# A change to a kernel

A Trainium2 kernel in raw Bass. Each change is traced through the code before it is run; then its result is given, and at the end why.

## The inputs

From the reference program:

~~~python
D_MODEL = 1024
BATCH = 1
SEQ = 512
DEPTH = 1
DEC_BATCH = 8
DEC_SEQ = 4
PAST_LEN = 4096
PAGE_SIZE = 128
HEAD_DIM = 64
MIX_WIDTH = D_MODEL
ML_WIDTH = D_MODEL // 4
ML_HEADS = ML_WIDTH // HEAD_DIM
ML_CHUNK = 64
LRU_WIDTH = D_MODEL // 4
LRU_BLOCKS = LRU_WIDTH // HEAD_DIM
LRU_C = 8.0
CONV_W = 4
NSA_WIDTH = MIX_WIDTH - ML_WIDTH - LRU_WIDTH
NSA_HEADS = NSA_WIDTH // HEAD_DIM
NSA_KV_HEADS = 2
NSA_REP = NSA_HEADS // NSA_KV_HEADS
NSA_KV_WIDTH = NSA_KV_HEADS * HEAD_DIM
CMP_BLK = 32
CMP_HID = 2 * HEAD_DIM
SLC_BLK = 64
N_SEL = 16
WINDOW = 512
WIN_QBLK = 128
SEL_QBLK = 128
FORCE_BONUS = 100.0
XA_HEADS = 4
XA_HEAD_DIM = 128
XA_INNER = XA_HEADS * XA_HEAD_DIM
N_MEM = 256
N_GROUPS = 4
EXP_PER_GROUP = 4
N_EXPERTS = N_GROUPS * EXP_PER_GROUP
EXP_FF = 256
TOP_FINE = 2
EPS = 1e-6
NEG = -1e30
IN_NAMES = ('ml_q', 'ml_k', 'ml_v', 'ml_o', 'ml_i', 'ml_f', 'lru_x', 'lru_g', 'nsa_q', 'k_cmp', 'v_cmp', 'k_slc', 'v_slc', 'k_win', 'v_win', 'nsa_gate')
~~~

The reference program's inputs, by name, type and shape:

~~~text
x_prompt: float32 [1, 512, 1024]
x_sample: float32 [8, 4, 1024]
cache_nsa_kv: float32 [1, 320, 128, 4, 2, 64]
state_nsa_win: float32 [1, 8, 512, 2, 2, 64]
state_mlstm_C: float32 [1, 8, 4, 64, 64]
state_mlstm_n: float32 [1, 8, 4, 64]
state_mlstm_m: float32 [1, 8, 4]
state_rglru_h: float32 [1, 8, 256]
state_rglru_conv: float32 [1, 8, 3, 256]
cache_mem_kv: float32 [1, 8, 256, 2, 4, 128]
page_table: int32 [8, 32]
mem_prompt: float32 [1, 256, 1024]
norm_mix: float32 [1, 1024]
w_in: float32 [1, 1024, 2848]
ml_i_bias: float32 [1, 4]
ml_f_bias: float32 [1, 4]
conv_w: float32 [1, 4, 256]
conv_b: float32 [1, 256]
lru_wa: float32 [1, 4, 64, 64]
lru_ba: float32 [1, 256]
lru_wx: float32 [1, 4, 64, 64]
lru_bx: float32 [1, 256]
lru_lambda: float32 [1, 256]
phi_w1: float32 [1, 2, 2048, 128]
phi_b1: float32 [1, 2, 128]
phi_w2: float32 [1, 2, 128, 64]
cmp_pos: float32 [1, 2, 32, 64]
mix_norm: float32 [1, 1024]
w_out: float32 [1, 1024, 1024]
norm_xa: float32 [1, 1024]
norm_mem: float32 [1, 1024]
xa_wq: float32 [1, 1024, 512]
xa_wkv: float32 [1, 1024, 1024]
xa_wo: float32 [1, 512, 1024]
norm_ffn: float32 [1, 1024]
router_gw: float32 [1, 1024, 4]
router_gb: float32 [1, 4]
router_ew: float32 [1, 1024, 16]
router_eb: float32 [1, 16]
exp_w_gate: float32 [1, 16, 1024, 256]
exp_w_up: float32 [1, 16, 1024, 256]
exp_w_down: float32 [1, 16, 256, 1024]
final_norm: float32 [1024]
~~~

## The kernel

This version passes the check below. Parts that the changes do not touch are left out, as marked.

~~~python
from contextlib import ExitStack
import numpy as np
import concourse.bass as bass
from concourse import mybir
F32 = mybir.dt.float32
I32 = mybir.dt.int32
F32R = mybir.dt.float32r
ALU = mybir.AluOpType
ACT = mybir.ActivationFunctionType
AX = mybir.AxisListType.X
P = 128
D = 1024
KT = D // P
TP = 512
NB, ST = 8, 4
# ... lines 16 to 18 left out
HD = 64
# ... lines 20 to 43 left out
for _name, _n in (("ident", P), ("ones", P), ("headones", P), ("causal", P), ("blocked", P), ("eps", 1),
# ... lines 45 to 53 left out
def shape_constants():
# ... lines 55 to 60 left out
    put("ident", np.eye(P))
# ... lines 62 to 131 left out
def build(nc, I, O, K):
    with ExitStack() as ctx:
# ... lines 134 to 136 left out
        bank = [ctx.enter_context(nc.psum_tensor(f"bank{n}", [P, 512], F32)) for n in range(8)]
        gemm_big, gemm_small = bank[0:2], bank[2:4]
        work = bank[4:8]
# ... lines 140 to 148 left out
        ident = const("ident")
# ... lines 150 to 185 left out
        def halves(par, width=NT):
            if width <= TP:
                return [(gemm_big[par][:, 0:width], 0)]
            return [(gemm_big[par][:, 0:HALF], 0), (gemm_small[par][:, 0:HALF], HALF)]
# ... lines 190 to 211 left out
        def act_copy(act, dst, par, n=NT):
            for bank_, at in halves(par, n):
                last = act.activation(dst[:, at:at + bank_.shape[1]], bank_, ACT.Copy)
            return last
        def dve_copy(dve, dst, par, n=NT):
            for bank_, at in halves(par, n):
                last = dve.tensor_copy(dst[:, at:at + bank_.shape[1]], bank_)
            return last
        def dve_add(dve, dst, par):
            for bank_, at in halves(par):
                last = dve.tensor_tensor(dst[:, at:at + HALF], bank_, dst[:, at:at + HALF], ALU.add)
# ... lines 223 to 304 left out
        with ExitStack() as c1:
# ... lines 306 to 316 left out
            with block:
# ... lines 318 to 370 left out
                def _(pe):
                    pe.wait_ge(const_here, 16)
                    n = 0
                    for j, (rows, _, _) in enumerate(tiles):
                        pe.wait_ge(x_here[j % 2], 16 * (j // 2 + 1))
                        for half in range(2):
                            if n >= 2:
                                pe.wait_ge(turned_out, n - 1)
                            for i in range(4):
                                k = 4 * half + i
                                mm = pe.transpose(work[n % 2][:, P * i:P * i + rows],
                                                  xtok[0:rows, j % 2, P * k:P * k + P], ident[0:rows, 0:rows])
# ... lines 383 to 386 left out
                    pe.transpose(work[n % 2][:, 0:V_END], vecs, ident[0:V_END, 0:V_END]).then_inc(turned, 1)
# ... lines 388 to 459 left out
        with nc.Block() as block:
# ... lines 461 to 490 left out
            def _(pe):
                for n, (srcs, rows, _) in enumerate(groups):
                    if n >= 4:
                        pe.wait_ge(tok_copied[n % 2], n // 2 - 1)
                    for i, src in enumerate(srcs):
                        mm = pe.transpose(work[n % 4][0:rows, P * i:P * i + P], src, ident)
# ... lines 497 to 501 left out
                for k in range(2):
                    mm = pe.transpose(work[n % 4][:, 32 * k:32 * k + 32], lru_state[:, P * k:P * k + P],
                                      ident[0:32, 0:32])
# ... lines 505 to 525 left out
        with ExitStack() as c3:
# ... lines 527 to 547 left out
            with nc.Block() as block:
# ... lines 549 to 571 left out
                def _(pe):
# ... lines 573 to 575 left out
                    for k in range(2):
                        for j in range(2):
                            if n >= 2:
                                pe.wait_ge(gates_done, n - 1)
                            pe.matmul(gemm_big[n % 2][:, :], wab[:, j, k, :], xc[:, k, 0:TP], start=True, stop=True)
                            pe.matmul(gemm_small[n % 2][:, 0:TS], wab[:, j, k, :], xc[:, k, TP:NT],
# ... lines 582 to 584 left out
                    for k in range(2):
                        pe.transpose(work[0][0:9, P * k:P * k + P], hl[:, k, :], ident)
                    for k in range(2):
                        mm = pe.transpose(work[1][0:27, P * k:P * k + P], cl[:, k, :], ident)
                    mm.then_inc(last_turned, 1)
                @block.scalar
                def _(act):
# ... lines 592 to 594 left out
                    for k in range(2):
                        for j, (dst, bias) in enumerate(((gr, V_BA), (gi, V_BX))):
                            act.wait_ge(lru_mm, n + 1)
                            act.activation(dst[:, k, 0:TP], gemm_big[n % 2][:, :], ACT.Sigmoid,
                                           bias=vecT[:, bias + k:bias + k + 1])
                            act.activation(dst[:, k, TP:NT], gemm_small[n % 2][:, 0:TS], ACT.Sigmoid,
# ... lines 601 to 688 left out
        def load_phi1(sp, dst, kv, sem_):
            sp.dma_start(dst[:, :, :], I["phi_w1"][0, kv].rearrange("(c p) h -> p c h", p=P)).then_inc(sem_, 16)
        with ExitStack() as c4:
# ... lines 692 to 737 left out
            with nc.Block() as block:
# ... lines 739 to 782 left out
                def _(pe):
                    pe.wait_ge(ml_in, 16 * 12)
                    for h in range(MLH):
                        if h >= 2:
                            pe.wait_ge(c0_out, h - 1)
                        for b in range(NB):
                            mm = pe.transpose(work[h % 2][0:HD, HD * b:HD * b + HD], Cn[0:HD, h, b, :],
                                              ident[0:HD, 0:HD])
                        mm.then_inc(c0_mm, 1)
                    for h in range(MLH):
                        mm = pe.transpose(work[2][0:HD, NB * h:NB * h + NB], n0[:, HD * h:HD * h + HD],
                                          ident[0:NB, 0:NB])
                    mm.then_inc(c0_mm, 1)
                    pe.wait_ge(rows_ready, 2)
                    for q in range(QT + 1):
                        at, n = (P * q, P) if q < QT else (TP, TS)
                        for j, row in enumerate((av, wrow)):
                            mm = pe.transpose(work[3][0:n, 8 * q + 4 * j:8 * q + 4 * j + 4], row[:, at:at + n],
                                              ident[0:MLH, 0:MLH])
# ... lines 802 to 810 left out
                    for h in range(MLH):
                        k, o = h // 2, HD * (h % 2)
                        s_bank = (work[1], gemm_big[0])[h % 2]
# ... lines 814 to 835 left out
                    for n, (h, kt) in enumerate(steps):
# ... lines 837 to 844 left out
                        pe.matmul(gemm_big[0][o:o + HD, P * kt:TP], tok[:, kt, TV + k, o:o + HD], w, **ends)
                        pe.matmul(gemm_big[1][o:o + HD, P * kt:TP], const("ones")[:, 0:HD], w, **ends)\
                            .then_inc(pv_done, 1)
                        if kt == QT - 1:
                            num, den = gemm_small[0][o:o + HD, 0:TS], gemm_small[1][o:o + HD, 0:TS]
# ... lines 850 to 857 left out
                            if o:
# ... lines 859 to 865 left out
                                pe.matmul(gemm_small[0][:, 64:64 + TS], const(f"pair{k}", MLH), emrow[:, TP:NT],
# ... lines 867 to 884 left out
                def _(act):
# ... lines 886 to 918 left out
                    for n, (h, kt) in enumerate(steps):
# ... lines 920 to 928 left out
                        if kt == QT - 1 and h % 2:
# ... lines 930 to 934 left out
                            act.activation(em[:, TP:NT], gemm_small[0][:, 64:64 + TS], ACT.Copy).then_inc(em_out, 1)
                @block.vector
                def _(dve):
# ... lines 938 to 987 left out
                    for h in range(MLH):
                        ins = dve.scalar_tensor_tensor(
                            out=Ws[:, h, :], in0=(work[1], gemm_big[0])[h % 2][0:TS, TS * (h // 2):TS * (h // 2) + TS],
                            scalar=HD ** -0.5, in1=Es[:, h, :], op0=ALU.mult, op1=ALU.mult)
                    ins.then_inc(samp_w, 1)
                    def finish(k):
                        dve.wait_ge(em_out, k + 1)
                        dve.wait_ge(pv_done, 2 * QT * (k + 1))
                        for cols_, big, small in ((slice(0, TP), gemm_big[1], None), (slice(TP, NT), None, gemm_small[1])):
# ... lines 997 to 1002 left out
                        dve.tensor_tensor(yT[:, k, 0:TP], gemm_big[0][:, :], dd[:, 0:TP], ALU.mult)
                        dve.tensor_tensor(yT[:, k, TP:NT], gemm_small[0][:, 0:TS], dd[:, TP:NT], ALU.mult)\
# ... lines 1005 to 1055 left out
        def turn_cmp(pe, raw, dst):
            for j in range(4):
                mm = pe.transpose(dst[:, P * j:P * j + P], raw[:, j, :, :].rearrange("p a d -> p (a d)"), ident)
# ... lines 1059 to 1065 left out
        def load_phi(sp, w1, w2, sem_):
            for kv in range(2):
                if w1[kv] is not None:
                    load_phi1(sp, w1[kv], kv, sem_)
            sp.dma_start(w2[:, 0, 0:HD], I["phi_w2"][0, 0]).then_inc(sem_, 16)
            sp.dma_start(w2[:, 1, HD:P], I["phi_w2"][0, 0]).then_inc(sem_, 16)
            sp.dma_start(w2[:, 2, 0:HD], I["phi_w2"][0, 1]).then_inc(sem_, 16)
# ... lines 1073 to 1077 left out
        with ExitStack() as c5:
# ... lines 1079 to 1091 left out
            with nc.Block() as block:
# ... lines 1093 to 1104 left out
                def _(pe):
                    for j in range(2):
                        turn_cmp(pe, raw[:, j, :, :, :], work[j]).then_inc(z_mm, 1)
                    pe.transpose(work[2][:, 0:32], pos[:, :], ident[0:32, 0:32]).then_inc(z_mm, 1)
# ... lines 1109 to 1176 left out
        with ExitStack() as c6:
# ... lines 1178 to 1193 left out
            with nc.Block() as block:
# ... lines 1195 to 1199 left out
                def _(pe):
# ... lines 1201 to 1211 left out
                    for qt in range(QT):
                        mm = pe.transpose(work[2][:, P * qt:P * qt + P],
                                          sc[:, qt, :, :, :].rearrange("p g r n -> p (g r n)"), ident)
# ... lines 1215 to 1223 left out
                    def values(n):
                        r, br, qt, g = steps6[n]
                        y = gemm_big[r % 2]
# ... lines 1227 to 1241 left out
                    for n, (r, br, qt, g) in enumerate(steps6):
# ... lines 1243 to 1248 left out
                        for kt in range(qt + 1):
                            mm = pe.transpose(gemm_small[n % 2][:, P * kt:P * kt + P], Pb[:, n % 4, P * kt:P * kt + P],
                                              ident)
# ... lines 1252 to 1256 left out
                def _(act):
# ... lines 1258 to 1265 left out
                    for n, (r, br, qt, g) in enumerate(steps6):
# ... lines 1267 to 1272 left out
                        act.activation(PT[:, n % 2, 0:L], gemm_small[n % 2][:, 0:L], ACT.Copy).then_inc(pt_out, 1)
                        if n % PER_R == 0 and n:
                            act.wait_ge(pv_mm, n)
                            act.activation(yT[:, 4 + r - 1, 0:TP], gemm_big[(r - 1) % 2][:, :], ACT.Copy)\
                                .then_inc(y_out, 1)
                    act.wait_ge(pv_mm, len(steps6))
                    act.activation(yT[:, 7, 0:TP], gemm_big[1][:, :], ACT.Copy).then_inc(y_out, 1)
# ... lines 1280 to 1335 left out
        with ExitStack() as c7:
# ... lines 1337 to 1344 left out
            sn = t7("sn", [R, 2, TS])
            rawc = t7("rawc", [P, CT // 2, 2, 2, P])
            kv = t7("kv", [P, CT, 2, 2, P])
            rw = t7("rw", [P, 4, 2, P])
            ZT = t7("ZTs", [P, 2, 16, G, NCB])
            hid = t7("hids", [P, 2, G, NCB])
            kc = t7("kcs", [P, NCB])
            vc = t7("vcs", [NCB, P])
            KTb = t7("KTb", [P, 2, 512])
            PTs, PT0 = t7("PTs", [P, 2, 8 * R]), t7("PT0", [P, 3 * R])
            pn = t7("pn", [R, NCB])
            sel = t7("sel", [R, 4, 65])
            top8 = t7("top8", [R, 2, 8])
            bnb = stdt[0:R, NB * NPB:NB * NPB + 1]
            st = t7("st", [R, 18])
            Os = t7("Os", [R, P])
            rawc2 = ring[:, :, :, :].rearrange("p u k n -> p (u k n)").rearrange("p (j a c n) -> p j a c n", a=2, c=2, n=P)
            c7_const, s_w2z, s_w2 = sem("past_here"), sem("w2s_zero"), sem("phis_here")
            rawc_here = [sem(f"rawc_here{j}") for j in range(CT)]
            raw0_here = [sem(f"raw0_here{j}") for j in range(CT // 2)]
            kv_here = [sem(f"kv_here{j}") for j in range(CT // 2)]
            rw_here = sem("rw_here")
            z_mm, h_mm, h_ready, kc_mm, kc_out = (sem(f"s_{n}") for n in ("z_mm", "h_mm", "h", "kc_mm", "kc_out"))
            z_out = [sem(f"s_z_out{n}") for n in ("a", "v")]
            cs_mm, pn_exp, pn_sub, pn_ready, imp_mm, imp_out = (
                sem(f"s_{n}") for n in ("cs_mm", "pn_exp", "pn_sub", "pn", "imp_mm", "imp_out"))
            kt_mm, kt_out, sl_mm, sl_out = (
                sem(f"s_{n}") for n in ("kt_mm", "kt_out", "sl_mm", "sl_out"))
            m_ready, e_ready, pt_mm, pt_out, o_mm, o_ready, ot_mm, chain7 = (
                sem(f"s_{n}") for n in ("m", "e", "pt_mm", "pt_out", "o_mm", "o", "ot_mm", "chain"))
            NKT = CT // 2 + 1
# ... lines 1376 to 1382 stand in the diff
            cache = I["cache_nsa_kv"][0].rearrange("n (p a) c g d -> n p a c (g d)", a=2)
            def page_numbers(eng_type, b, j):
                _, page = nc.values_load_multi_w_load_instructions(
                    pages[0:1, bass.ds(b * NPB + 2 * j, 16)], engines=[eng_type],
                    min_val=0,
                    max_val=I["cache_nsa_kv"].shape[1] - 1)
                return page
            def page_half(eng, dst, page, half, kinds):
                return eng.dma_start(dst[64 * half:64 * half + 64, :, :, :].rearrange("p a c n -> p a (c n)"),
                                    cache[bass.ds(page, 1), :, :, kinds, :].rearrange(
                                        "n p a c m -> p (n a) (c m)"))
            def raw_slot(j):
                return rawc[:, j, :, :, :] if j < CT // 2 else rawc2[:, j - CT // 2, :, :, :]
            def load_raw(eng, kind, here, b, tiles, turned):
                for j in tiles:
                    if j % 8 == 0:
                        page = page_numbers(kind, b, j)
                    if turned is not None:
                        eng.wait_ge(z_mm, turned + (j + 1))
                        eng.wait_ge(pg_here, 16)
                    for half in range(2):
                        page_half(eng, raw_slot(j), page[2 * (j % 8) + half], half, slice(0, 2)).then_inc(here(j), 16)
            early, late = range(CT // 2), range(CT // 2, CT)
            SP, POOL = mybir.EngineType.SP, mybir.EngineType.Pool
            COPIER = [0, 1, 0, 0, 1, 0, 0, 1, 0, 1, 0, 0, 1, 0, 1, 0]
            def probs(n):
                if n == 0:
                    return [(pn[:, :], vc[:, :], 0, P), (sn[:, 1, :], vnew[:, 1, :], 2, TS), (sn[:, 0, :], vnew[:, 0, :], 1, TS)]
                if n == 1:
                    return [(sw[:, P * i:P * i + P], rw[:, i, 1, :], 2, P) for i in range(4)]
                return [(ss[:, 256 * j + a:256 * j + 256:2], kv[:, j, a, 1, :], 1, P)
                        for j in range(4 * n - 8, 4 * n - 4) for a in range(2)]
# ... lines 1415 to 1420 stand in the diff
            def copy_z(copy, eng, b, tiles, who):
                for j in tiles:
                    if COPIER[j] != who:
                        continue
                    eng.wait_ge(z_mm, b * CT + (j + 1))
# ... lines 1426 to 1432 stand in the diff
                @block.sync
                def _(sp):
                    sp.dma_start(past[:, :], K["past"]).then_inc(c7_const, 16)
                    sp.wait_ge(s_w2z, 1)
                    load_phi(sp, w1, w2, s_w2)
                    sp.wait_ge(pg_here, 16)
                    def load_kv(b):
                        sp.wait_ge(o_mm, b * NPT_ + 2)
                        sp.dma_start(rw[:, :, :, :], I["state_nsa_win"][0, bass.ds(b, 1)].rearrange(
                            "b (c p) v g d -> p (b c) v (g d)", p=P)).then_inc(rw_here, 16)
                        for j in range(CT):
                            if j % 8 == 0:
                                page = page_numbers(SP, b, j)
                            sp.wait_ge(o_mm, b * NPT_ + (3 + j // 4))
                            for half in range(2):
                                page_half(sp, kv[:, j, :, :, :], page[2 * (j % 8) + half], half, slice(2, 4)).then_inc(kv_here[j // 2], 16)
                    load_raw(sp, SP, lambda j: raw0_here[j - CT // 2], 0, late, None)
                    with sp.Fori(0, NB) as b:
                        load_kv(b)
                @block.gpsimd
                def _(pool):
                    pool.memset(w2[:, :, :], 0.0).then_inc(s_w2z, 1)
                    pool.wait_ge(pg_here, 16)
                    load_raw(pool, POOL, lambda j: rawc_here[j], 0, early, None)
                    load_raw(pool, POOL, lambda j: rawc_here[j], 1, early, 0)
                    with pool.Fori(0, NB - 2) as b:
                        load_raw(pool, POOL, lambda j: rawc_here[j], b + 1, late, b * CT)
                        load_raw(pool, POOL, lambda j: rawc_here[j], b + 2, early, b * CT + CT)
                    load_raw(pool, POOL, lambda j: rawc_here[j], NB - 1, late, (NB - 2) * CT)
                @block.tensor
                def _(pe):
                    pe.wait_ge(s_w2, 80)
                    def turn_raw(b, tiles):
                        for j in tiles:
                            if j in early:
                                pe.wait_ge(rawc_here[j], b * 32 + 32)
                            elif b == 0:
                                pe.wait_ge(raw0_here[j - CT // 2], 32)
                            else:
                                pe.wait_ge(rawc_here[j], b * 32)
# ... lines 1473 to 1479 stand in the diff
                            pe.wait_ge(z_out[who], b * COPIER.count(who) + COPIER.count(who))
                        hidden(pe, w1, ZT, NCB, work[2]).then_inc(h_mm, 1)
                    def compressed_keys(b):
                        pe.wait_ge(h_ready, b + 1)
                        if b:
                            pe.wait_ge(sl_out, b * NKT)
                        for g in range(G):
                            pe.matmul(gemm_big[0][:, 0:NCB], w2[:, g, :], hid[:, 0, g, :], start=(g == 0), stop=(g == 1))
                        for g in range(G):
                            mm = pe.matmul(gemm_big[0][:, P + HD * g:P + HD * g + HD], hid[:, 1, g, :], w2[:, 2, 0:HD],
                                           start=True, stop=True)
                        mm.then_inc(kc_mm, 1)
                    def compressed_scores(b):
                        pe.wait_ge(kc_out, b + 1)
                        pe.matmul(gemm_big[1][0:R, 0:NCB], QB[:, b, :], kc[:, :], start=True, stop=True)
                        for i, new in enumerate((ksn, kwn)):
                            mm = pe.matmul(gemm_big[1][0:R, P * (2 + i):P * (2 + i) + TS], QB[:, b, :], new[:, :],
                                           start=True, stop=True)
                        mm.then_inc(cs_mm, 1)
                    def importance(b):
                        pe.wait_ge(pn_ready, b + 1)
                        pe.matmul(gemm_big[1][0:R, P:2 * P], const("grp", R), pn[:, :], start=True, stop=True)\
                            .then_inc(imp_mm, 1)
                    def keys(b, n):
                        if n < CT // 2:
                            pe.wait_ge(kv_here[n], b * 64 + 64)
                        else:
                            pe.wait_ge(rw_here, b * 16 + 16)
                        if n >= 2:
# ... lines 1509 to 1514 stand in the diff
                        mm.then_inc(kt_mm, 1)
                    def scores(b, n):
                        pe.wait_ge(kt_out, b * NKT + n + 1)
                        if n >= 2:
                            pe.wait_ge(sl_out, b * NKT + n - 1)
                        elif n == 0:
                            pe.wait_ge(imp_out, b + 1)
                        pe.matmul(gemm_big[n % 2][0:R, :], QB[:, b, :], KTb[:, n % 2, :],
                                  start=True, stop=True).then_inc(sl_mm, 1)
                    def turn(b, n):
                        if n == 2:
                            pe.wait_ge(e_ready, b * 2 + 2)
                            settled_pe(pe)
                        for i, (src, _, _, m) in enumerate(probs(n)):
                            mm = pe.transpose(work[n % 2][0:m, R * i:R * i + R], src, ident[0:R, 0:R])
                        mm.then_inc(pt_mm, 1)
                    def values(b, n):
                        pe.wait_ge(pt_out, b * NPT_ + n + 1)
                        for i, (_, val, br, m) in enumerate(probs(n)):
                            if (n, i) == (0, 2):
                                continue
                            left = PT0[0:m, R * i:R * i + R] if n == 0 else PTs[0:m, n % 2, R * i:R * i + R]
                            if (n, i) == (2, 0):
                                _, new, _, rows = probs(0)[2]
                                pe.matmul(o_at(1), PT0[0:rows, 2 * R:3 * R], new, start=True, stop=False)
                            mm = pe.matmul(o_at(br), left, val, start=(n == 0),
                                           stop=(n, i) in ((0, 0), (1, 3), (NPT_ - 1, 7)))
                        mm.then_inc(o_mm, 1)
                    def turn_out(b):
                        pe.wait_ge(o_ready, b + 1)
                        settled_pe(pe, bank_=work[2])
                        pe.transpose(work[3][:, 3 * P:3 * P + R], Os[:, :], ident[0:R, 0:R]).then_inc(ot_mm, 1)
# ... lines 1547 to 1553 stand in the diff
                    importance(0)
                    for b in range(NB):
                        more = b + 1 < NB
                        for n in range(NKT):
                            if 1 <= n and n + 1 < NKT:
                                keys(b, n + 1)
                            scores(b, n)
# ... lines 1561 to 1567 stand in the diff
                            copied(pe, b + 1, CT - 1)
                        pe.wait_ge(e_ready, b * 2 + 1)
                        settled_pe(pe)
                        turn(b, 0)
                        turn(b, 1)
                        values(b, 0)
                        turn(b, 2)
                        values(b, 1)
                        if more:
                            compressed_keys(b + 1)
                        turn(b, 3)
# ... lines 1579 to 1586 stand in the diff
                        values(b, 4)
                        if more:
                            keys(b + 1, 0)
                        values(b, 5)
                        if more:
                            keys(b + 1, 1)
                    turn_out(NB - 1)
                @block.scalar
                def _(act):
                    def copy(dst, src):
                        return act.activation(dst, src, ACT.Copy)
                    def compressed(b):
                        act.wait_ge(h_mm, b + 1)
                        for kv_ in range(2):
                            ins = act.activation(hid[:, kv_, :, :].rearrange("p g n -> p (g n)"),
                                                 work[2][:, 256 * kv_:256 * kv_ + 256], ACT.Gelu_apprx_tanh,
                                                 bias=hb[:, kv_:kv_ + 1])
                        ins.then_inc(h_ready, 1)
                        act.wait_ge(kc_mm, b + 1)
                        act.activation(kc[:, :], gemm_big[0][:, 0:NCB], ACT.Copy)
                        if b:
                            act.wait_ge(o_mm, b * NPT_ + 1)
                        act.activation(vc[:, :], gemm_big[0][:, P:2 * P], ACT.Copy).then_inc(kc_out, 1)
                        act.wait_ge(pn_sub, b + 1)
                        act.activation(pn[:, :], pn[:, :], ACT.Exp, bias=st[:, 1:2], accum_out=st[:, 2:3])\
                            .then_inc(pn_exp, 1)
                    def keys_out(b, n):
                        act.wait_ge(kt_mm, b * NKT + n + 1)
                        if n >= 2:
                            act.wait_ge(sl_mm, b * NKT + n - 1)
                        elif b:
                            act.wait_ge(sl_mm, b * NKT)
                        if n < CT // 2:
                            dst = KTb[:, n % 2, :].rearrange("q (j p a) -> q j a p", j=2, a=2)
                            src = gemm_small[n % 2][:, :].rearrange("q (j a p) -> q j a p", j=2, a=2)
                        else:
# ... lines 1623 to 1628 stand in the diff
                    for b in range(NB):
# ... lines 1630 to 1636 stand in the diff
                        act.activation(sw[:, :], sw[:, :], ACT.Exp, bias=st[:, 7:8], accum_out=st[:, 8:9])
                        act.activation(sn[:, 1, :], sn[:, 1, :], ACT.Exp, bias=st[:, 7:8], accum_out=st[:, 9:10])
                        act.wait_ge(m_ready, b * 2 + 2)
                        act.activation(sn[:, 0, :], sn[:, 0, :], ACT.Exp, bias=st[:, 4:5], accum_out=st[:, 6:7])\
                            .then_inc(e_ready, 1)
                        act.activation(ss[:, :], ss[:, :], ACT.Exp, bias=st[:, 4:5], accum_out=st[:, 5:6])\
# ... lines 1643 to 1648 stand in the diff
                def _(dve):
                    c = Chain(dve, chain7)
                    def compressed_scores(b):
                        dve.wait_ge(cs_mm, b + 1)
                        if b:
                            dve.wait_ge(pt_mm, b * NPT_ - NPT_ + 1)
                        settled(dve)
                        c.step(dve.tensor_tensor_reduce(pn[:, :], gemm_big[1][0:R, 0:NCB], const("bcmp", R), 1.0, -3e38,
                                                        ALU.add, ALU.max, st[:, 0:1]))
                        dve.tensor_scalar(st[:, 1:2], st[:, 0:1], -1.0, None, ALU.mult).then_inc(pn_sub, 1)
                        settled(dve)
                        for i in range(2):
                            ins = dve.tensor_tensor_reduce(
                                sn[:, i, :], gemm_big[1][0:R, P * (2 + i):P * (2 + i) + TS],
                                const("bnew", R)[:, TS * b:TS * b + TS], 1.0, -3e38, ALU.add, ALU.max,
                                st[:, 10 + i:11 + i])
                        c.step(ins)
                    def normalize(b):
                        dve.wait_ge(pn_exp, b + 1)
                        c.step(dve.reciprocal(st[:, 3:4], st[:, 2:3]))
                        dve.tensor_scalar(pn[:, :], pn[:, :], st[:, 3:4], None, ALU.mult).then_inc(pn_ready, 1)
                    def select(b):
                        dve.wait_ge(imp_mm, b + 1)
                        two = gemm_big[1][0:R, P:2 * P].rearrange("p (n a) -> p n a", a=2)
                        c.step(dve.tensor_copy(sel[:, 3, 0:64], two[:, :, 1]))
                        dve.tensor_tensor(sel[:, 0, 0:64], two[:, :, 0], sel[:, 3, 0:64], ALU.add).then_inc(imp_out, 1)
                        dve.wait_ge(imp_out, b + 1)
                        c.step(dve.memset(sel[:, 0, 64:65], 0.0))
                        c.step(dve.tensor_tensor(sel[:, 0, :], sel[:, 0, :], const("bonus", R), ALU.add))
                    def select_top(i):
# ... lines 1679 to 1690 left out
                    def scores_out(b, n):
# ... lines 1692 to 1698 left out
                        dve.tensor_tensor(dst, gemm_big[n % 2][0:R, :], table, ALU.add).then_inc(sl_out, 1)
                    def turned(b, n):
                        dve.wait_ge(pt_mm, b * NPT_ + n + 1)
                        if n == 0:
                            if b:
                                dve.wait_ge(o_mm, b * NPT_ + 3)
                            dve.tensor_copy(PT0[:, 0:R], work[0][:, 0:R])
                            dve.tensor_copy(PT0[0:TS, R:3 * R], work[0][0:TS, R:3 * R]).then_inc(pt_out, 1)
                        else:
                            k = R * len(probs(n))
                            if b or n >= 3:
                                dve.wait_ge(o_mm, (b + 1) * NPT_ + n - 1)
                            dve.tensor_copy(PTs[:, n % 2, 0:k], work[n % 2][:, 0:k]).then_inc(pt_out, 1)
                    def scales(b):
                        dve.wait_ge(e_ready, b * 2 + 2)
                        c.step(dve.tensor_tensor(st[:, 5:6], st[:, 5:6], st[:, 6:7], ALU.add))
                        c.step(dve.tensor_tensor(st[:, 8:9], st[:, 8:9], st[:, 9:10], ALU.add))
                        c.step(dve.reciprocal(st[:, 5:6], st[:, 5:6]))
                        c.step(dve.reciprocal(st[:, 8:9], st[:, 8:9]))
                        c.step(dve.tensor_tensor(st[:, 5:6], st[:, 5:6], gq[:, b, 1:2], ALU.mult))
                        c.step(dve.tensor_tensor(st[:, 8:9], st[:, 8:9], gq[:, b, 2:3], ALU.mult))
                    def merge(b):
                        dve.wait_ge(o_mm, b * NPT_ + 2 * NPT_)
                        c.step(dve.tensor_scalar(Os[:, :], o_at(0), gq[:, b, 0:1], None, ALU.mult))
                        c.step(dve.scalar_tensor_tensor(out=Os[:, :], in0=o_at(1), scalar=st[:, 5:6],
                                                        in1=Os[:, :], op0=ALU.mult, op1=ALU.add))
                        dve.scalar_tensor_tensor(out=Os[:, :], in0=o_at(2), scalar=st[:, 8:9],
                                                 in1=Os[:, :], op0=ALU.mult, op1=ALU.add).then_inc(o_ready, 1)
                    def place(b):
                        dve.wait_ge(ot_mm, b + 1)
                        for g in range(G):
                            rows = slice(HD * g, HD * g + HD)
                            dve.tensor_copy(
# ... lines 1732 to 1737 stand in the diff
                    select_top(0)
                    select_top(1)
                    select_mask()
                    dve.wait_ge(c7_const, 16)
                    for b in range(NB):
                        more = b + 1 < NB
                        for n in range(NKT):
                            scores_out(b, n)
                            if n == 1 and b:
                                place(b - 1)
                            if n == 4:
# ... lines 1749 to 1755 stand in the diff
                        dve.tensor_scalar(st[:, 7:8], st[:, 12:13], -1.0, None, ALU.mult).then_inc(m_ready, 1)
                        masked(1)
                        c.step(dve.tensor_tensor(st[:, 13:14], st[:, 16:17], st[:, 17:18], ALU.max))
                        c.step(dve.tensor_tensor(st[:, 13:14], st[:, 13:14], st[:, 10:11], ALU.max))
                        dve.tensor_scalar(st[:, 4:5], st[:, 13:14], -1.0, None, ALU.mult).then_inc(m_ready, 1)
                        scales(b)
                        turned(b, 0)
                        turned(b, 1)
                        turned(b, 2)
                        if more:
# ... lines 1766 to 1771 stand in the diff
                        if more:
                            select(b + 1)
                            select_top(0)
                            select_top(1)
                            select_mask()
                        merge(b)
                    place(NB - 1)
        sem.end_part()
        def tile_of(x, it, u):
            return x[:, bass.ds(it * RING + u, 1), :].rearrange("p a n -> p (a n)")
        NR, NQ = 4 + NE, QT + 1
        rb = ctx.enter_context(nc.sbuf_tensor("rb", [P, NR], F32))
        with ExitStack() as c8:
            nparts = [c8.enter_context(nc.sbuf_tensor(n, [P, KT, NT], F32R)) for n in ("n_high", "n_low")]
            wparts = [c8.enter_context(nc.sbuf_tensor(n, [P, 2, KT, P], F32R)) for n in ("w8_high", "w8_low")]
            rw_ = c8.enter_context(nc.sbuf_tensor("rw_", [P, KT, NR], F32))
            rparts = [c8.enter_context(nc.sbuf_tensor(n, [P, KT, NR], F32R)) for n in ("r_high", "r_low")]
            r_here, rw_high, rw_split, lt_mm, lt_out = (sem(n) for n in ("r_here", "rw_high", "rw_split", "lt_mm", "lt_out"))
            lgT = stdt[0:NR, :]
            cross = c8.enter_context(ExitStack())
            nT = cross.enter_context(nc.sbuf_tensor("nT", [P, KT, NT], F32))
            qx = cross.enter_context(nc.sbuf_tensor("qx", [P, XH, NT], F32))
            ox = yT[:, 0:XH, :]
            heads = cross.enter_context(nc.sbuf_tensor("heads", [P, KT * 16 + D], F32))
            hstd = stdt[0:16, :]
            heads_here = sem("heads_here")
            hsq, hss, hsd, hinv, hspread, y_norm = (
                sem(f"head_{n}") for n in ("sq", "sum", "std", "inv", "spread", "norm"))
            with nc.Block() as block:
                @block.sync
# ... lines 1802 to 1892 left out
            with ExitStack() as c9:
# ... lines 1894 to 1918 left out
                with nc.Block() as block:
# ... lines 1920 to 1931 left out
                    def _(pe):
                        for i in range(2):
                            for h in (2 * i, 2 * i + 1):
                                for c in range(2):
                                    mm = pe.transpose(work[i][:, NM * (h % 2) + P * c:NM * (h % 2) + P * c + P],
                                                      memtok[:, c, P * h:P * h + P], ident)
# ... lines 1938 to 1945 left out
                        def values(n):
# ... lines 1947 to 1950 left out
                            for c in range(2):
                                mm = pe.matmul(gemm_big[h % 2][:, P * qt:P * qt + P],
# ... lines 1953 to 1958 left out
                        for n in range(len(steps9)):
# ... lines 1960 to 1965 left out
                            for c in range(2):
                                mm = pe.transpose(gemm_small[n % 2][:, P * c:P * c + P], Px[:, n % 2, P * c:P * c + P],
                                                  ident)
# ... lines 1969 to 1974 left out
                        def turn(b):
# ... lines 1976 to 1978 left out
                            for i in range(2):
                                for h in (2 * i, 2 * i + 1):
                                    for c in range(2):
                                        at = NM * (h % 2) + P * c
                                        mm = pe.transpose(work[i][:, at:at + P], kx[:, b % 2, c, P * h:P * h + P], ident)
# ... lines 1984 to 1995 left out
                        for c in range(2):
                            mm = pe.transpose(work[3][:, P * c:P * c + P], Pm[:, P * c:P * c + P], ident)
# ... lines 1998 to 2001 left out
                        for b in range(NB):
                            for h in range(XH):
                                for c in range(2):
                                    at = P * c + 16 * b + ST * h
                                    mm = pe.matmul(gemm_big[0][:, TS * h + ST * b:TS * h + ST * b + ST],
# ... lines 2007 to 2010 left out
                    def _(act):
# ... lines 2012 to 2018 left out
                        for n, (h, qt) in enumerate(steps9):
# ... lines 2020 to 2024 left out
                            act.activation(PTx[:, n % 2, :], gemm_small[n % 2][:, 0:NM], ACT.Copy).then_inc(xt_out, 1)
                            if qt == 1 and h:
                                act.wait_ge(xv_mm, QT * h)
                                act.activation(ox[:, h - 1, 0:TP], gemm_big[(h - 1) % 2][:, :], ACT.Copy)\
                                    .then_inc(xo_out, 1)
                        act.wait_ge(xv_mm, len(steps9))
                        act.activation(ox[:, XH - 1, 0:TP], gemm_big[(XH - 1) % 2][:, :], ACT.Copy).then_inc(xo_out, 1)
# ... lines 2032 to 2043 left out
                    def _(dve):
# ... lines 2045 to 2078 left out
                        dve.tensor_copy(ox[:, :, TP:NT], gemm_big[0][:, 0:P].rearrange("p (h t) -> p h t", h=XH))
# ... lines 2080 to 2142 left out
        with ExitStack() as c11:
# ... lines 2144 to 2188 left out
            with nc.Block() as block:
# ... lines 2190 to 2257 left out
                def _(pe):
                    for q in range(NQ):
                        n = rows_of[q]
                        mm = pe.transpose(work[2][0:n, NR * q:NR * q + NR], lgT[:, P * q:P * q + n], ident[0:NR, 0:NR])
                    mm.then_inc(l_mm, 1)
                    n = 0
                    for src in (yT, xT):
                        for q in range(NQ):
                            rows, at = rows_of[q], P * q
                            for half in range(2):
                                if n >= 2:
                                    pe.wait_ge(tk_out, n - 1)
                                for i in range(4):
                                    mm = pe.transpose(work[n % 2][0:rows, P * i:P * i + P],
                                                      src[:, 4 * half + i, at:at + rows], ident)
# ... lines 2273 to 2291 left out
                    def turn_slot(n):
# ... lines 2293 to 2297 left out
                        for k in range(KT):
                            mm = pe.transpose(work[k // 4][:, P * (k % 4):P * (k % 4) + P], view[:, k, :], ident)
                        mm.then_inc(xt_mm, 1)
                    def gate_up(n):
# ... lines 2302 to 2307 left out
                        for k in range(KT):
                            mm = pe.matmul(gemm_big[n % 2][:, :].rearrange("p (m f) -> p m f", m=2), XT[:, n % 2, k, :],
                                           w[:, :, k, :], start=(k == 0), stop=(k == KT - 1))
                        mm.then_inc(gu_mm, 1)
                    def turn_hidden(n):
# ... lines 2313 to 2316 left out
                        for j in range(2):
                            mm = pe.transpose(work[2][:, P * j:P * j + P], view[:, j, :], ident)
                        mm.then_inc(ht_mm, 1)
                    def down(n):
# ... lines 2321 to 2325 left out
                        for half in range(2):
                            for j in range(2):
                                at = D * j + 512 * half
                                mm = pe.matmul(gemm_small[half][:, :], hT[:, n % 2, j, :], wdn[:, n % 3, at:at + 512],
# ... lines 2330 to 2344 left out
                def _(act):
# ... lines 2346 to 2363 left out
                    def take_y(n):
# ... lines 2365 to 2367 left out
                        act.activation(ysl[:, n % 2, 0:512], gemm_small[0][:, :], ACT.Copy).then_inc(y_act, 1)
                    turned(0)
                    for n in range(NSL):
# ... lines 2371 to 2373 left out
                        act.activation(sl[:, n % 2, :], gemm_big[n % 2][:, 0:FF], ACT.Silu).then_inc(sl_ready, 1)
# ... lines 2375 to 2388 left out
                def _(dve):
# ... lines 2390 to 2497 left out
                    def take_y(n):
# ... lines 2499 to 2501 left out
                        dve.tensor_copy(ysl[:, n % 2, 512:D], gemm_small[1][:, :]).then_inc(y_dve, 1)
                    turned(0)
                    for n in range(NSL):
# ... lines 2505 to 2509 left out
                        dve.tensor_tensor(hid[:, n % 2, :], gemm_big[n % 2][:, FF:2 * FF], sl[:, n % 2, :], ALU.mult)\
# ... lines 2511 to 2569 left out
~~~

## The check

Each version is built for the chip and then run in the instruction-level simulator with its race detector on. The run must end, and the outputs must be finite and agree with the reference within bounds. A version can fail by a data race, a semaphore race, a deadlock, NaN or inf, wrong values, a read of memory that it has not written, or a refusal by the build. The simulator fills memory that was never written with NaN and refuses most reads of bytes that still belong to an earlier tile.

## Change 1, to the kernel above

~~~diff
--- before.py
+++ after.py
@@ -1376,7 +1376,7 @@
             NPT_ = 6
             def settled(dve):
                 dve.memset(bnb[:, 0:1], 0.0)
-            def settled_pe(pe, n=0, sem_=None, bank_=gemm_small[1]):
+            def settled_pe(pe, n=0, sem_=None, bank_=gemm_big[0]):
                 ins = pe.transpose(bank_[:, 0:P], ident, ident)
                 if n:
                     ins.then_inc(sem_, n)
@@ -1415,6 +1415,11 @@
             def o_at(br):
                 at = P * (0, 2, 1)[br]
                 return work[3][0:R, at:at + P]
+            AHEAD = 4
+            def with_step(n):
+                return range(AHEAD + 3 * n // 2, AHEAD + 3 * (n + 1) // 2)
+            def z_bank(j):
+                return gemm_small[j % 2] if j < AHEAD else work[j % 2]
             def copied(eng, b, j):
                 who = COPIER[j]
                 eng.wait_ge(z_out[who], b * COPIER.count(who) + (COPIER[:j].count(who) + 1))
@@ -1426,7 +1431,7 @@
                     for g in range(G):
                         for a in range(2):
                             ins = copy(ZT[HD * a:HD * a + HD, :, :, g, 8 * j:8 * j + 8],
-                                       work[j % 2][HD * g:HD * g + HD, 256 * a:256 * a + 256].rearrange(
+                                       z_bank(j)[HD * g:HD * g + HD, 256 * a:256 * a + 256].rearrange(
                                            "p (v n c) -> p v c n", v=2, c=16))
                     ins.then_inc(z_out[who], 1)
             with nc.Block() as block:
@@ -1473,7 +1478,7 @@
                             if j >= 2:
                                 copied(pe, b, j - 2)
                             for i in range(4):
-                                mm = pe.transpose(work[j % 2][:, P * i:P * i + P], raw_slot(j)[:, i // 2, i % 2, :], ident)
+                                mm = pe.transpose(z_bank(j)[:, P * i:P * i + P], raw_slot(j)[:, i // 2, i % 2, :], ident)
                             mm.then_inc(z_mm, 1)
                     def hide(b):
                         for who in range(2):
@@ -1509,6 +1514,8 @@
                             pe.wait_ge(kt_out, b * NKT + n - 1)
                         elif b:
                             pe.wait_ge(kt_out, b * NKT)
+                        if n < 2:
+                            copied(pe, b + 1 if 0 < b < NB - 1 else min(b, 1), AHEAD - 2 + n)
                         for i in range(4):
                             src = kv[:, 2 * n + i // 2, i % 2, 0, :] if n < CT // 2 else rw[:, i, 0, :]
                             mm = pe.transpose(gemm_small[n % 2][:, P * i:P * i + P], src, ident)
@@ -1547,7 +1554,9 @@
                     settled_pe(pe, NPT_, o_mm)
                     turn_raw(0, range(CT))
                     hide(0)
+                    turn_raw(1, range(2))
                     compressed_keys(0)
+                    turn_raw(1, range(2, AHEAD))
                     keys(0, 0)
                     compressed_scores(0)
                     keys(0, 1)
@@ -1561,7 +1570,7 @@
                             if n == 0 and b:
                                 turn_out(b - 1)
                             if more and n < CT // 2:
-                                turn_raw(b + 1, [2 * n, 2 * n + 1])
+                                turn_raw(b + 1, with_step(n))
                         if more:
                             hide(b + 1)
                             copied(pe, b + 1, CT - 2)
@@ -1579,8 +1588,12 @@
                         values(b, 2)
                         if more:
                             compressed_scores(b + 1)
+                        if b + 2 < NB:
+                            turn_raw(b + 2, range(2))
                         turn(b, 4)
                         values(b, 3)
+                        if b + 2 < NB:
+                            turn_raw(b + 2, range(2, AHEAD))
                         turn(b, 5)
                         if more:
                             importance(b + 1)
@@ -1623,6 +1636,7 @@
                             dst, src = KTb[:, n % 2, :], gemm_small[n % 2][:, :]
                         act.activation(dst, src, ACT.Copy).then_inc(kt_out, 1)
                     copy_z(copy, act, 0, range(CT), 0)
+                    copy_z(copy, act, 1, range(AHEAD), 0)
                     compressed(0)
                     keys_out(0, 0)
                     keys_out(0, 1)
@@ -1630,7 +1644,7 @@
                         more = b + 1 < NB
                         for n in range(2, NKT + 1):
                             if more:
-                                copy_z(copy, act, b + 1, [2 * n - 4, 2 * n - 3], 0)
+                                copy_z(copy, act, b + 1, with_step(n - 2), 0)
                             if n < NKT:
                                 keys_out(b, n)
                         act.wait_ge(m_ready, b * 2 + 1)
@@ -1643,6 +1657,8 @@
                             .then_inc(e_ready, 1)
                         if more:
                             compressed(b + 1)
+                            if b + 2 < NB:
+                                copy_z(copy, act, b + 2, range(AHEAD), 0)
                             keys_out(b + 1, 0)
                             keys_out(b + 1, 1)
                 @block.vector
@@ -1732,6 +1748,7 @@
                                 yT[rows, 4:8, TP + b * ST:TP + b * ST + ST],
                                 work[3][rows, 3 * P + 16 * g:3 * P + 16 * g + 16].rearrange("p (r t) -> p r t", r=REP))
                     copy_z(dve.tensor_copy, dve, 0, range(CT), 1)
+                    copy_z(dve.tensor_copy, dve, 1, range(AHEAD), 1)
                     compressed_scores(0)
                     normalize(0)
                     select(0)
@@ -1749,7 +1766,7 @@
                                 dve.wait_ge(sl_out, b * NKT + 4)
                                 masked(0)
                             if more and n < CT // 2:
-                                copy_z(dve.tensor_copy, dve, b + 1, [2 * n, 2 * n + 1], 1)
+                                copy_z(dve.tensor_copy, dve, b + 1, with_step(n), 1)
                         dve.wait_ge(sl_out, b * NKT + NKT)
                         c.step(dve.tensor_reduce(st[:, 12:13], sw[:, :], AX, ALU.max))
                         c.step(dve.tensor_tensor(st[:, 12:13], st[:, 12:13], st[:, 11:12], ALU.max))
@@ -1766,6 +1783,8 @@
                             compressed_scores(b + 1)
                         turned(b, 3)
                         turned(b, 4)
+                        if b + 2 < NB:
+                            copy_z(dve.tensor_copy, dve, b + 2, range(AHEAD), 1)
                         if more:
                             normalize(b + 1)
                         turned(b, 5)
~~~

### Trace

1. The hunks in diff order.
 - `settled_pe`: default bank goes from `gemm_small[1]` to `gemm_big[0]`.
 - `AHEAD = 4`, `with_step(n)` and `z_bank(j)` are new: tiles j 0..3 use `gemm_small[j % 2]`, later ones `work[j % 2]`.
 - `copy_z` reads `z_bank(j)`; `turn_raw` writes it.
 - `keys` gains a `copied` wait for n < 2, on `z_out`.
 - PE start: `turn_raw(1, range(2))` before `compressed_keys(0)`, `turn_raw(1, range(2, AHEAD))` after it.
 - PE loop: `with_step(n)` replaces the pair of tiles; two `turn_raw(b + 2, ...)` calls are added late in the body.
 - ScalarE: `copy_z(copy, act, 1, range(AHEAD), 0)` before `compressed(0)`; `with_step(n - 2)` in the loop; `copy_z` of b + 2 after `compressed(b + 1)`.
 - VectorE: `copy_z` of batch 1 before `compressed_scores(0)`; `with_step(n)`; `copy_z` of b + 2 after `turned(b, 4)`.

2. `settled_pe` in `gemm_big[0]`. NKT is 16 // 2 + 1 = 9, so step 8 of `scores` also writes `gemm_big[0]`. Can the dummy transpose meet the VectorE read of that bank? It follows `pe.wait_ge(e_ready, b * 2 + 1)`. ScalarE reaches that increment after `m_ready`, which VectorE raises after `dve.wait_ge(sl_out, b * NKT + NKT)`. The bank has been read by then. The second dummy, in `turn(b, 2)`, still precedes `compressed_keys(b + 1)`. The operands are the same `ident`, and [128, 128] fp32 fits one bank. Those two uses are ordered.

3. `with_step`. n = 0 gives range(4, 5); n = 1 gives 5, 6; n = 2 gives 7; n = 3 gives 8, 9; n = 4 gives 10; n = 5 gives 11, 12; n = 6 gives 13; n = 7 gives 14, 15. Together that is tiles 4..15 once each. ScalarE calls it with n - 2 for n = 2..9, so 0..7, the same sets. With tiles 0..3 ahead, each batch is covered.

4. `work` banks at the first late tile. Tile 4 of batch b + 1 writes `work[0]` in step 0, though its `copied` names tile 2. Was `work[0]` read out? In the previous batch `turned(b, 4)` read it, and `values(b, 4)` on PE waited for that `pt_out`. Tile 5 takes `work[1]`, read by `turned(b, 5)` before `values(b, 5)` could issue. For batch 1, `hide(0)` waited for every `z_out` of batch 0. The reuse of `work` is closed by those waits.

5. Start of PE against start of ScalarE. PE issues `turn_raw(0, range(CT))`, whose 16 tiles bring `z_mm` to 16, then `hide(0)`, which waits for all of batch 0's copies and raises `h_mm` to 1. ScalarE and VectorE do those copies first, so this part runs: tile j waits only for tile j - 2, and copies wait for `z_mm` j + 1.

6. PE next runs `turn_raw(1, range(2))`. Tile 0 waits for `rawc_here[0]` >= 64, and the Pool queue's second load gives it after `z_mm` >= 1. Tiles 0 and 1 have no `copied` wait. `z_mm` becomes 17, then 18. PE then enters `compressed_keys(0)`, whose first line is `pe.wait_ge(h_ready, b + 1)`, that is `h_ready` >= 1.

7. Who raises `h_ready`? Only `ins.then_inc(h_ready, 1)` in ScalarE's `compressed(b)`. In program order ScalarE now runs `copy_z(copy, act, 0, range(CT), 0)`, then `copy_z(copy, act, 1, range(AHEAD), 0)`, and only then `compressed(0)`. `COPIER` begins 0, 1, 0, 0, so ScalarE's share of tiles 0..3 is 0, 2 and 3.

8. Run that share. Tile 0: `eng.wait_ge(z_mm, b * CT + (j + 1))` is `z_mm` >= 17, met. Tile 2: `z_mm` >= 19. The count stands at 18. Tile 2 of batch 1 is transposed by `turn_raw(1, range(2, AHEAD))`, which stands after `compressed_keys(0)` in PE's stream.

9. Could anything else lift `z_mm` to 19, or `h_ready` to 1? In this part `z_mm` is incremented only by `mm.then_inc(z_mm, 1)` in `turn_raw`; the `c5` part's incrementing of a like-named handle precedes the new `sem("s_z_mm")`. Pool only waits on it. VectorE copies tile 1 of batch 1 and then waits in `compressed_scores(0)` for `cs_mm`, which PE raises still later. Could PE step over its wait? The Trainium skill's TensorE page allows only LDWEIGHTS to be pulled ahead, with MATMULs in program order, and a later transpose is a MATMUL behind a wait in that stream. ScalarE's queue is strict FIFO by the same page. So PE waits for ScalarE's `h_ready`, and ScalarE waits for PE's nineteenth `z_mm`. The cycle holds on every schedule.

10. The same pairing inside the loop. There ScalarE runs `compressed(b + 1)` before `copy_z(copy, act, b + 2, ...)`, and PE runs `compressed_keys(b + 1)` before `turn_raw(b + 2, range(2))`. Both orders agree, so the cycle belongs to the prologue alone.

11. The new wait in `keys`. For b = 1..6 it names batch b + 1, tiles 2 and 3, the last writers' contents of the two `gemm_small` banks. For b = 7 it names batch 1, long copied, with no tile ahead. For b = 0, `min(b, 1)` is 0: it waits for batch 0's tile 2, although `turn_raw(1, range(2, AHEAD))` would just have put batch 1's tile 2 in `gemm_small[0]`. Does another line order ScalarE's copy of it before the write by `keys(0, 0)`? `elif b` adds no wait at b = 0, and `kv_here` concerns a DMA. No printed line does, so this would be an unordered overwrite and a bank conflict, if execution came that far.

12. Ranking. The overwrite in `keys(0, 0)` lies behind `compressed_keys(0)`, which PE never passes. The first failure to expect is the certain stop: PE at `h_ready` >= 1, ScalarE at `z_mm` >= 19 with the count at 18. The forecast is a deadlock.

Verdict before the run: it deadlocks (chance of passing: 3 in 100).

### Result

The version deadlocked.

~~~text
DeadlockException: Deadlock detected!
simulate(): machine quiescent with 42 timeline(s) still parked — deadlock:
  core 0 I-14844: parked on SemWait { wait: SyncWait { sync_type: semaphore, id: 209, ant_name: Some("s_o_mm"), wait_mode: sem_ge_reg, wait_value: None, wait_reg: Some("SP_tmp_4237") }, receive_overhead_ns: 0 }
  core 0 I-5725: parked on SemWait { wait: SyncWait { sync_type: semaphore, id: 188, ant_name: Some("s_z_mm"), wait_mode: sem_ge_reg, wait_value: None, wait_reg: Some("Pool_tmp_5722") }, receive_overhead_ns: 8 }
  core 0 I-6192: parked on SemWait { wait: SyncWait { sync_type: semaphore, id: 190, ant_name: Some("s_h"), wait_mode: sem_ge_imm, wait_value: Some(1), wait_reg: None }, receive_overhead_ns: 29 }
[cut]
~~~

## Trying a fix

Steps 6 to 9: the message's `s_h` wait for 1 is `compressed_keys(0)`. The cut list hides ScalarE's `s_z_mm` wait for 19. Tiles 2 and 3 must precede that call. Step 11's wait in `keys(0, n)` must name batch 1, and is mended too.

~~~diff
--- before.py
+++ after.py
@@ -1516,5 +1516,5 @@
                             pe.wait_ge(kt_out, b * NKT)
                         if n < 2:
-                            copied(pe, b + 1 if 0 < b < NB - 1 else min(b, 1), AHEAD - 2 + n)
+                            copied(pe, min(b + 1, NB - 1), AHEAD - 2 + n)
                         for i in range(4):
                             src = kv[:, 2 * n + i // 2, i % 2, 0, :] if n < CT // 2 else rw[:, i, 0, :]
@@ -1555,7 +1555,6 @@
                     turn_raw(0, range(CT))
                     hide(0)
-                    turn_raw(1, range(2))
+                    turn_raw(1, range(AHEAD))
                     compressed_keys(0)
-                    turn_raw(1, range(2, AHEAD))
                     keys(0, 0)
                     compressed_scores(0)
~~~

All four tiles raise `z_mm` to 20 before PE waits for `h_ready`; ScalarE and VectorE copy them without needing anything later from PE. The `keys` wait then covers tiles 2 and 3 of the next batch, and for the last batch it is already met after `hide(7)`. The new waits close no cycle in the prologue or loop. The remaining risk is a hidden bank reuse or a left-out line, and it looks small. Chance of passing: 90 in 100.

The patched version passed the check.

The pass bears out that the second hunk, in the prologue, cures the deadlock: PE stopped before its first call of `keys`, so the first hunk could not have freed it. The patched version was not run on a chip. The tries say step 11's wait "must name batch 1". That is false: `compressed_keys(0)` already waits for `h_ready`, raised after ScalarE's copies of tiles 2 and 3. The `keys` hunk adds no order, and no run tested it alone. Only the placement of tiles 2 and 3 after `compressed_keys(0)` is given up.

## Why change 1 failed

Each engine's stream meets its waits in order, so a producer must not stand behind a wait that its consumer satisfies only after taking that product; the code's program order gives this rule. Before the change ScalarE went from batch 0's copies straight to `compressed(0)`, owing PE nothing of batch 1. A chip would hang too: the debugging page lists unsatisfiable semaphore waits as a cause of hangs, and the ScalarE queue is strict FIFO.

The trace in hindsight. The forecast of a deadlock was right, and steps 6 to 9 decided it.

Step 11 is false at "No printed line does". `compressed_keys(0)`, which precedes `keys(0, 0)`, waits for `h_ready` >= 1, and ScalarE raises that after its copies of batch 1's tiles 0, 2 and 3. Once PE passes that wait, those reads of the two `gemm_small` banks are over. When tile 3 is transposed before `keys(0, 1)`, its `copied` wait covers VectorE's read of tile 1. Step 12 repeats the error with "The overwrite in `keys(0, 0)`".

The patched version passed with both lines changed, so its pass does not show that the old `keys` wait was at fault; the printed order shows that it was not.

To carry over. When work for the next batch is hoisted into a prologue, lay each engine's stream side by side and check that every hoisted consumer's producer is issued before the producing engine waits on anything that consumer's engine does later. Before calling a reuse unordered, follow the earlier semaphore waits in program order as well as the new one.
